# A change to a kernel

A Trainium2 kernel in Tile. Each change is traced through the code before it is run; then its result is given, and at the end why.

## The inputs

From the reference program:

~~~python
D_MODEL = 1024
BATCH = 1
SEQ = 1024
DEPTH = 2
HEAD_DIM = 64
A_Q_HEADS = 8
A_KV_HEADS = 2
A_GROUP = A_Q_HEADS // A_KV_HEADS
WINDOW = 128
BLOCK = 128
B_HEADS = 8
A_WIDTH = A_Q_HEADS * HEAD_DIM
A_KV_WIDTH = A_KV_HEADS * HEAD_DIM
B_WIDTH = B_HEADS * HEAD_DIM
ATTN_WIDTH = A_WIDTH + B_WIDTH
ATTN_SPLITS = (A_WIDTH, A_KV_WIDTH, A_KV_WIDTH, B_WIDTH, B_WIDTH, B_WIDTH, B_HEADS, ATTN_WIDTH)
ATTN_IN = sum(ATTN_SPLITS)
REL_BUCKETS = 32
REL_MAX_EXACT = 16
REL_MAX_DIST = 128
LRU_WIDTH = D_MODEL
LRU_BLOCKS = 8
LRU_BLOCK_W = LRU_WIDTH // LRU_BLOCKS
CONV_WIDTH = 4
LRU_C = 8.0
N_ATTN_LAYERS = (DEPTH + 1) // 2
N_LRU_LAYERS = DEPTH // 2
EPS = 1e-6
kernel_name = "hybrid_swa_fox_rglru_adaln"
_drawn_inputs = setup_inputs
def setup_inputs(seed: int = 0) -> dict:
    key = jax.random.key(seed)
    ks = jax.random.split(key, 22)
    nrm = lambda k, shape, s: jax.random.normal(k, shape, jnp.float32) * s
    a0 = jax.random.uniform(ks[19], (N_LRU_LAYERS, LRU_WIDTH), jnp.float32, 0.9, 0.999) ** (1.0 / LRU_C)
    return {
        "x": nrm(ks[0], (BATCH, SEQ, D_MODEL), 1.0),
        "c": nrm(ks[1], (BATCH, D_MODEL), 1.0),
        "rel_bias": nrm(ks[2], (REL_BUCKETS, A_Q_HEADS), 0.2),
        "norm_g": 1.0 + nrm(ks[3], (DEPTH, D_MODEL), 0.05),
        "ada_w": nrm(ks[4], (DEPTH, D_MODEL, 3 * D_MODEL), 0.3 * D_MODEL ** -0.5),
        "ada_b": nrm(ks[5], (DEPTH, 3 * D_MODEL), 0.02),
        "attn_w_in": nrm(ks[6], (N_ATTN_LAYERS, D_MODEL, ATTN_IN), D_MODEL ** -0.5),
        "attn_sinks": nrm(ks[7], (N_ATTN_LAYERS, A_Q_HEADS), 0.5),
        "attn_b_f": jax.random.uniform(ks[8], (N_ATTN_LAYERS, B_HEADS), jnp.float32, 1.0, 4.0),
        "attn_w_out": nrm(ks[9], (N_ATTN_LAYERS, ATTN_WIDTH, D_MODEL), ATTN_WIDTH ** -0.5),
        "lru_w_in": nrm(ks[10], (N_LRU_LAYERS, D_MODEL, 2 * LRU_WIDTH), D_MODEL ** -0.5),
        "lru_conv_w": nrm(ks[11], (N_LRU_LAYERS, CONV_WIDTH, LRU_WIDTH), CONV_WIDTH ** -0.5),
        "lru_conv_b": nrm(ks[12], (N_LRU_LAYERS, LRU_WIDTH), 0.02),
        "lru_w_a": nrm(ks[13], (N_LRU_LAYERS, LRU_BLOCKS, LRU_BLOCK_W, LRU_BLOCK_W), LRU_BLOCK_W ** -0.5),
        "lru_b_a": nrm(ks[14], (N_LRU_LAYERS, LRU_WIDTH), 0.02),
        "lru_w_x": nrm(ks[15], (N_LRU_LAYERS, LRU_BLOCKS, LRU_BLOCK_W, LRU_BLOCK_W), LRU_BLOCK_W ** -0.5),
        "lru_b_x": nrm(ks[16], (N_LRU_LAYERS, LRU_WIDTH), 0.02),
        "lru_lambda": jnp.log(a0) - jnp.log1p(-a0),
        "lru_w_out": nrm(ks[17], (N_LRU_LAYERS, LRU_WIDTH, D_MODEL), LRU_WIDTH ** -0.5),
        "final_g": 1.0 + nrm(ks[18], (D_MODEL,), 0.05),
    }
def setup_inputs(seed=0):
    import zlib
    import numpy as np
    out = dict(_drawn_inputs(seed))
    spreads = {}
    factors = {'rel_bias': 8.0,
     'norm_g': 7.075,
     'ada_b': 2.854,
     'attn_sinks': 200.0,
     'attn_b_f': 3.761,
     'lru_conv_b': 4.899,
     'lru_b_a': 42.905,
     'lru_b_x': 36.412}
    for name, (base, spread) in spreads.items():
        noise = np.random.default_rng([zlib.crc32(name.encode()), seed]).standard_normal(out[name].shape)
        drawn = base * np.exp(spread * noise) if base else spread * noise
        out[name] = __import__('jax').numpy.asarray(drawn.astype(out[name].dtype))
    for name, factor in factors.items():
        out[name] = (out[name] * factor).astype(out[name].dtype)
    return out
~~~

## The kernel

This version passes the check below. Parts that the changes do not touch are left out, as marked.

~~~python
import math
from contextlib import ExitStack
import numpy as np
import concourse.bass as bass
import concourse.tile as tile
from concourse import mybir
from concourse.masks import make_identity
from concourse._compat import with_exitstack
F32 = mybir.dt.float32
F32R = mybir.dt.float32r
AF = mybir.ActivationFunctionType
ALU = mybir.AluOpType
PSUM = bass.MemoryType.PSUM
P = 128
S = 1024
D = 1024
KT = D // P
HALF = 512
NB = S // P
BIG = 3.0e38
# ... lines 21 to 23 left out
C_CW, C_CB, C_BA, C_BX, C_LAM = 80, 112, 120, 128, 136
NCOL = 144
T_AK, T_AQ, T_GATE, T_BQ, T_BK, T_BV = 0, 1, 5, 13, 17, 21
# ... lines 27 to 48 left out
):
    nc = tc.nc
    act, dve, gp, pe = nc.scalar, nc.vector, nc.gpsimd, nc.tensor
    def copy(out, in_, scale=1.0):
        act.activation(out, in_, AF.Copy, scale=scale)
    def mul(eng, out, a, b):
        eng.tensor_tensor(out=out, in0=a, in1=b, op=ALU.mult)
    def add(eng, out, a, b):
        eng.tensor_tensor(out=out, in0=a, in1=b, op=ALU.add)
    def sub(eng, out, a, b):
        eng.tensor_tensor(out=out, in0=a, in1=b, op=ALU.subtract)
    const = ctx.enter_context(tc.tile_pool(name="const", bufs=1))
    wp = ctx.enter_context(tc.tile_pool(name="wp", bufs=1))
    hl = ctx.enter_context(tc.tile_pool(name="hl", bufs=1))
    dram = ctx.enter_context(tc.tile_pool(name="dram", bufs=1, space=bass.MemoryType.DRAM))
    psA = ctx.enter_context(tc.tile_pool(name="psA", bufs=2, space=PSUM))
    psB = ctx.enter_context(tc.tile_pool(name="psB", bufs=2, space=PSUM))
    def ps_mm(name):
        return psA.tile([P, 512], F32, tag="mm", name=name)
    def ps_s(name):
        return psB.tile([P, 512], F32, tag="s", name=name)
    def ps_t(name):
        return psB.tile([P, 512], F32, tag="t", name=name)
    def hl_tile(slot, name, dt=F32R):
        return hl.tile([P, KT, HALF], dt, tag=f"hl{slot}", name=name)
    def ps_o(name):
        return psA.tile([P, 512], F32, tag="o", name=name)
    ident = const.tile([P, P], F32, name="ident")
    make_identity(nc, ident)
    ones = const.tile([P, P], F32, name="ones")
# ... lines 79 to 83 left out
    nsink = const.tile([P, 8], F32, name="nsink")
# ... lines 85 to 88 left out
    def log1p_exp_neg_abs(out, z, pool, shape, tag):
# ... lines 90 to 101 left out
        mul(dve, c, c, r)
        sub(dve, out, l, c)
    cact = const.tile([P, KT], F32, name="cact")
    ce = const.tile([P, KT], F32, name="ce")
    act.activation(ce, col[:, C_C : C_C + 8], AF.Exp, scale=-1.0)
    dve.tensor_scalar(out=ce, in0=ce, scalar1=1.0, scalar2=None, op0=ALU.add)
    dve.reciprocal(ce, ce)
    mul(dve, cact, ce, col[:, C_C : C_C + 8])
    l0 = ctx.enter_context(ExitStack())
# ... lines 111 to 117 stand in the diff
        t = gyp.tile([P, KT, HALF], F32, tag="gy", name=f"x_{h}")
# ... lines 119 to 127 stand in the diff
                    dve.tensor_scalar(out=acc, in0=ch[:, i], scalar1=cact[:, 0:1], scalar2=None, op0=ALU.mult)
                else:
                    dve.scalar_tensor_tensor(
# ... lines 131 to 136 stand in the diff
                pm[:, 2 * j : 2 * j + 2], acc[:, j * P : (j + 1) * P], ones[:, 0:2], start=True, stop=True,
            )
        pv = pm[:, 0:16].rearrange("p (j two) -> p j two", two=2)[:, :, 0]
        for j0, n, lay, c0 in goes:
            ab = C_AB0 + 24 * lay + c0
            add(dve, mod[:, lay, c0 : c0 + n], pv[:, j0 : j0 + n], col[:, ab : ab + n])
    def scale_of(lay, k0, k1):
        g0 = C_G0 + 8 * lay
        dve.scalar_tensor_tensor(
# ... lines 146 to 160 stand in the diff
        act.activation(y, v, AF.Sqrt)
        dve.reciprocal(y, y)
        mul(dve, t, y, y)
        mul(dve, t, t, v)
        dve.tensor_scalar(out=t, in0=t, scalar1=-0.5, scalar2=1.5, op0=ALU.mult, op1=ALU.add)
        mul(dve, v, y, t)
        vb = pool.tile([P, nt, P], F32, tag=tags[0], name=f"vb_{name}", bufs=2)
        dve.tensor_copy(vb, v.rearrange("p (i two) -> p i two", two=2)[:, :, 0:1].to_broadcast([P, nt, P]))
        prs = ps_t(f"rs_{name}")
        for i in range(nt):
            pe.transpose(prs[:, i * P : (i + 1) * P], vb[:, i], ident)
        rs = pool.tile([P, w], F32, tag=tags[1], name=f"rsb_{name}", bufs=2)
        copy(rs, prs[:, :w])
        return rs
    def modulate(xn, lay, hi, lo, ks):
        for k in ks:
            act.activation(hi[:, k], xn[:, k], AF.Identity, bias=mod[:, lay, k : k + 1], scale=gsc[:, lay, k : k + 1])
            dve.tensor_scalar(
                out=xn[:, k], in0=xn[:, k], scalar1=gsc[:, lay, k : k + 1], scalar2=mod[:, lay, k : k + 1],
# ... lines 180 to 199 stand in the diff
    def split_w(src, shape, name):
        raw = wp.tile(shape, F32, tag="raw", name=f"raw_{name}", bufs=2)
        nc.sync.dma_start(raw, src)
        hi = wp.tile(shape, F32R, tag="whi", name=f"whi_{name}", bufs=4)
        lo = wp.tile(shape, F32R, tag="wlo", name=f"wlo_{name}", bufs=4)
        split(raw, hi, lo)
        return hi, lo
    def load_tile(src, name):
        parts = [split_w(src[:, 4 * i : 4 * i + 4], [P, 4, P], f"{name}_{i}") for i in range(2)]
        return [(parts[k // 4][0][:, k % 4], parts[k // 4][1][:, k % 4]) for k in range(KT)]
    def gemm(ps, w, xhi, xlo, ks=range(KT), first=True, last=True):
        for k in ks:
            whi, wlo = w[k]
            for i, (a, b) in enumerate(((whi, xhi), (wlo, xhi), (whi, xlo))):
                pe.matmul(
                    ps, a, b[:, k], start=(first and k == ks[0] and i == 0), stop=(last and k == ks[-1] and i == 2)
                )
    hh = [hl_tile(2 * h, f"hh_{h}") for h in range(2)]
    hlo = [hl_tile(2 * h + 1, f"hlo_{h}") for h in range(2)]
    def proj(ti, name, use):
        w = load_tile(wt[ti], name)
        for h in range(2):
            ps = ps_mm(f"ps_{name}_{h}")
            gemm(ps, w, hh[h], hlo[h])
            use(h, ps)
    gy = [None, None]
    def use_gate(i, h, ps):
        sg = at.tile([P, HALF], F32, tag="pth", name=f"sg_{i}_{h}")
        act.activation(sg, ps, AF.Sigmoid)
# ... lines 229 to 238 stand in the diff
    def start_weights(ks):
        for i in range(NS):
            raw = wp.tile([P, 4, P], F32, tag="raw", name=f"raws_{i}_{ks[0]}", bufs=2)
# ... lines 242 to 260 stand in the diff
    sw = [[(t[0][:, k], t[1][:, k]) for k in range(KT)] for t in stiles]
    sps = [(ps_mm, ps_s, ps_o)[i // 2](f"pst_{i}") for i in range(NS)]
    for ks in (K0, K1):
        for i in range(NS):
# ... lines 265 to 289 stand in the diff
            for i, (a, b) in enumerate(((hh[h], whi), (hh[h], wlo), (hlo[h], whi))):
                pe.matmul(
                    ps[:, :NV], a[:, k, o : o + P], b[:, k % 4], start=(k == 0 and i == 0),
                    stop=(k == KT - 1 and i == 2),
                )
        for v, c0 in ((va, 0), (vb0, 136)):
            src = ps[:, c0 : c0 + P].rearrange("p (h d) -> p h d", h=2)
            copy(v[:, tb, :, 0:64], src)
            sub(dve, v[:, tb, :, 64:128], src, r32(v[:, tb, :, 0:64]))
        add(dve, z[:, tb], ps[:, 128:136], bfb)
# ... lines 300 to 306 stand in the diff
            pe.transpose(pt[0:8, i * P : (i + 1) * P], lf[:, 4 * q + i], ident)
        for i in range(4):
            b = 4 * q + i
            dve.tensor_tensor_scan(
                out=loc[:, b * P : (b + 1) * P], data0=ones[0:8], data1=pt[0:8, i * P : (i + 1) * P],
                initial=0.0, op0=ALU.mult, op1=ALU.add,
            )
    gd = dram.tile([8, NB, S], F32, name="gd")
    cur = loc
# ... lines 316 to 322 stand in the diff
            dve.tensor_copy(nxt[:, n * P :], cur[:, n * P :])
            cur = nxt
        else:
            loc8 = at.tile([8, NB], F32, tag="loc8", name="loc8", bufs=1)
            dve.tensor_copy(loc8, loc.rearrange("h (n s) -> h n s", n=NB)[:, :, P - 1])
# ... lines 328 to 336 stand in the diff
    add(dve, mrow, pr[0:8, 0:384], mrow)
    rd = dram.tile([8, 384], F32, name="rd")
    nc.scalar.dma_start(rd, mrow)
    flip = at.tile([P, P], F32, tag="rb", name="flip", bufs=2)
    gp.memset(flip, 0.0)
# ... lines 342 to 363 stand in the diff
            for hd, (a, b) in enumerate(((0, 64), (64, 0))):
                copy(q[hd][a : a + 64, o], ps[a : a + 64], scale=-0.125)
                dve.scalar_tensor_tensor(
                    out=q[hd][b : b + 64, o], in0=ps[a : a + 64], scalar=-0.125,
                    in1=r32(q[hd][a : a + 64, o]), op0=ALU.mult, op1=ALU.subtract,
                )
        return use
    def use_k(kh, kl, both):
        def use(h, ps):
            o = slice(h * HALF, (h + 1) * HALF)
            for hd, (a, b) in enumerate(((0, 64), (64, 0))):
                copy(kh[hd][a : a + 64, o], ps[a : a + 64])
                lo = kl[hd][a : a + 64, o]
                sub(dve, lo, ps[a : a + 64], r32(kh[hd][a : a + 64, o]))
                gp.tensor_copy(kh[hd][b : b + 64, o], r32(kh[hd][a : a + 64, o]))
                if both:
                    gp.tensor_copy(kl[hd][b : b + 64, o], r32(lo))
# ... lines 381 to 383 left out
    HI = (slice(0, 64), slice(64, 128))
    def scores(ps, q, hd, n, kh, kl, ks):
        nq = slice(n * P, (n + 1) * P)
        pe.matmul(ps, q[:, nq], kh[:, ks], start=True, stop=False)
        pe.matmul(ps, q[HI[hd], nq], kl[HI[hd], ks], start=False, stop=True)
    def split_t(pt, w, name):
        hi = at.tile([P, HALF], F32R, tag="pth", name=f"pth_{name}")
        lo = at.tile([P, HALF], F32R, tag="ptl", name=f"ptl_{name}")
# ... lines 392 to 405 stand in the diff
        pt = ps_t(f"rbT_{name}")
# ... lines 407 to 450 stand in the diff
                            o[:, r * 256 : (r + 1) * 256], va[:, n - 1 + f, kv],
                            src[:, (f - f0) * 256 : (f - f0 + 1) * 256],
# ... lines 453 to 517 stand in the diff
            copy(t, ps)
            pt = ps_t(f"vT_{name}_{h}")
            for i in range(4):
                pe.transpose(pt[:, i * P : (i + 1) * P], t[:, i * P : (i + 1) * P], ident)
            for hd in range(2):
                src = pt.rearrange("p (t h d) -> p t h d", t=4, h=2)[:, :, hd]
                o = v[:, 4 * h : 4 * h + 4, hd]
                copy(o[:, :, 0:64], src)
                sub(dve, o[:, :, 64:128], src, r32(o[:, :, 0:64]))
        return use
    kha = [t4("KH", f"kha_{i}", F32R) for i in range(2)]
    kla = [t4("KL", f"kla_{i}", F32R, bufs=2) for i in range(2)]
    proj(T_AK, "ak", use_k(kha, kla, True))
    qs = qtiles("aq_0")
    proj(T_AQ, "aq_0", use_q(qs, "aq_0"))
    def proj_b(p):
        q = qtiles(f"bq_{p}")
        proj(T_BQ + p, f"bq_{p}", use_q(q, f"bq_{p}"))
        kh = [t4("KH", f"khb_{p}_{i}", F32R) for i in range(2)]
        kl = t4("KL", f"klb_{p}", F32R, bufs=2)
        proj(T_BK + p, f"bk_{p}", use_k(kh, [kl, kl], False))
        if p == 0:
            v = vb0
        else:
# ... lines 542 to 549 stand in the diff
        else:
# ... lines 551 to 559 stand in the diff
    def residual(xn, ps, lay, e):
        dve.scalar_tensor_tensor(
            out=xn, in0=ps, scalar=mod[:, lay, 16 + e : 17 + e], in1=xn, op0=ALU.mult, op1=ALU.add
        )
    def square_sum(sqa, xn, e, pool, name):
        if e == 0:
            act.activation(sqa, xn, AF.Square)
# ... lines 567 to 573 stand in the diff
    for ti in range(KT - 1):
        split_act(ti, 0, yh[0], yl[0])
    for e in range(KT):
        nc.sync.dma_start(x1[0][:, e], xT[:, 0, e])
        w = load_tile(wo0[e], f"o0a_{e}")
        ps = ps_mm(f"ps_o0a_{e}")
        gemm(ps, w, yh[0], yl[0], range(KT - 1))
        residual(x1[0][:, e], ps, 0, e)
    split_act(KT - 1, 0, yh[0], yl[0])
    l0a.close()
    l0b = ctx.enter_context(ExitStack())
# ... lines 585 to 592 stand in the diff
        a, b = (hl_tile(slots[i], f"h1{'hl'[i]}_{h}") for i in range(2))
        modulate(t, 1, a, b, range(KT))
        h1h.append(a)
        h1l.append(b)
    yl.append(xp.tile([P, KT, HALF], F32R, tag="yl1", name="yl_1", bufs=1))
    for ti in range(KT):
        split_act(ti, 1, yh[1], yl[1])
    raw = xp.tile([P, KT, P], F32, tag="w7", name="w7_raw", bufs=1)
    nc.sync.dma_start(raw, wo0.rearrange("e p k c -> p e k c")[:, :, KT - 1])
    w7 = [xp.tile([P, KT, P], F32R, tag=f"w7{i}", name=f"w7_{i}", bufs=1) for i in range(2)]
    split(raw, *w7)
    sqa = xp.tile([P, HALF], F32, tag="sqa", name="sqa_0", bufs=2)
    for e in range(KT):
        ps = ps_s(f"ps_o0b_{e}")
        gemm(ps, {KT - 1: (w7[0][:, e], w7[1][:, e])}, yh[0], yl[0], range(KT - 1, KT))
# ... lines 608 to 617 stand in the diff
        gemm(ps, w, yh[1], yl[1])
# ... lines 619 to 624 stand in the diff
    l1 = ctx.enter_context(ExitStack())
    y1p = ctx.enter_context(tc.tile_pool(name="y1p", bufs=1, reuse_waits="tile"))
    rp = l1.enter_context(tc.tile_pool(name="rp", bufs=1, reuse_waits="tile"))
# ... lines 628 to 632 left out
    add(dve, sp, sp, nl)
    nsp = const.tile([P, KT], F32, name="nsp")
    dve.tensor_scalar(out=nsp, in0=sp, scalar1=-8.0, scalar2=None, op0=ALU.mult)
# ... lines 636 to 652 stand in the diff
    def use_x(c):
        xr = xrs[c] = rt("xr", c, w=S + 3, bufs=2)
        xc = xcs[c] = rt("xc", c, bufs=2)
        gp.memset(xr[:, 0:3], 0.0)
        def use(h, ps):
            o = h * HALF
            copy(xr[:, 3 + o : 3 + o + HALF], ps)
            act.activation(
                xc[:, o : o + HALF], ps, AF.Identity, bias=col[:, C_CB + c : C_CB + c + 1],
                scale=col[:, C_CW + 24 + c : C_CW + 25 + c],
            )
        return use
    def recurrence(c):
# ... lines 666 to 675 left out
        for src, cb, t in ((wa, C_BA, "r"), (wx, C_BX, "i")):
            whi, wlo = split_w(src[:, c], [P, P], f"w{t}_{c}")
# ... lines 678 to 687 left out
        act.activation(th, r, AF.Tanh, scale=sp[:, c : c + 1])
        act.activation(a_, r, AF.Exp, scale=nsp[:, c : c + 1])
        act.activation(a2, a_, AF.Square)
        dve.scalar_tensor_tensor(out=th, in0=a2, scalar=1.0, in1=th, op0=ALU.add, op1=ALU.mult)
        act.activation(th, th, AF.Sqrt, bias=tiny)
# ... lines 693 to 695 left out
        dve.tensor_tensor_scan(out=hs_, data0=a_, data1=i_, initial=0.0, op0=ALU.mult, op1=ALU.add)
    def use_g(c):
        def use(h, ps):
            hs = slice(h * HALF, (h + 1) * HALF)
            sg = rp.tile([P, HALF], F32, tag="sg", name=f"sg_r{c}_{h}", bufs=2)
            act.activation(sg, ps, AF.Sigmoid)
            mul(dve, sg, ps, sg)
            mul(gp, sg, sg, hss[c][:, hs])
# ... lines 704 to 724 stand in the diff
            residual(xn[:, e], ps[:, :tw], 1, e)
# ... lines 726 to 732 stand in the diff
                nc.sync.dma_start(outT[:, h, e - 1 : e + 1, o : o + tw], xn[:, e - 1 : e + 1])
def _buckets(n):
    n = np.arange(n, dtype=np.int32)
    nf = np.maximum(n, 1).astype(np.float32)
    large = 16 + (np.log(nf / np.float32(16)) / np.float32(math.log(128 / 16)) * np.float32(16)).astype(np.int32)
    return np.where(n < 16, n, np.minimum(large, 31))
# ... lines 739 to 766 left out
        "wl": tiles(f["lru_w_in"][0]),
        "wa": f["lru_w_a"][0].transpose(1, 0, 2),
        "wx": f["lru_w_x"][0].transpose(1, 0, 2),
        "wo1": tiles(f["lru_w_out"][0]),
# ... lines 771 to 777 left out
def kernel(**inputs):
# ... lines 779 to 782 left out
    args = [
# ... lines 784 to 792 left out
~~~

## The check

Each version is built for the chip and then run in the instruction-level simulator with its race detector on. The run must end, and the outputs must be finite and agree with the reference within bounds. A version can fail by a data race, a semaphore race, a deadlock, NaN or inf, wrong values, a read of memory that it has not written, or a refusal by the build. The simulator fills memory that was never written with NaN and refuses most reads of bytes that still belong to an earlier tile. Tile gives a tile its slot at its first write; tiles of one tag take their slots in the order in which the code first writes them, while other ready work may be reordered; a deadlock over slots is found when the kernel is built. The race detector takes semaphore waits and drains, with what follows from them, as order. Queue order serves between TensorE's matmuls and transposes, except in the row-tile case below; on another engine it does not order a compute instruction's write after an earlier compute instruction's read, whatever the distance. It also counts as data races, when nothing orders them, two engines on one PSUM bank and 32-partition quadrant, reads included; two matmuls from different row tiles of one tiling mode into one bank and quadrant; and two Pool instructions in which different Q7 cores both read or both write the same 16 partitions, the cores being counted from each operand's start partition. A wait on an engine's compute instruction covers its earlier compute instructions. Most reads of SBUF or PSUM bytes last written under another tensor's name are refused, padding included.

## Change 1, to the kernel above

~~~diff
--- before.py
+++ after.py
@@ -111,7 +111,10 @@
     gyp = l0.enter_context(tc.tile_pool(name="gyp", bufs=2, reuse_waits="tile"))
     l0a = ctx.enter_context(ExitStack())
     at = l0a.enter_context(tc.tile_pool(name="at", bufs=2, reuse_waits="tile"))
-    def t4(tag, name, dt=F32, bufs=3):
+    NP = 4
+    BUFS = {"P": NP, "Q": 4, "KH": 3, "KL": 2}
+    def t4(tag, name, dt=F32, bufs=None):
+        bufs = bufs or BUFS[tag]
         return at.tile([P, 1024], dt, tag=tag, name=name, bufs=bufs)
     xh = []
     for h in range(2):
@@ -119,9 +122,9 @@
         xh.append(t)
     mod = const.tile([P, 2, 24], F32, name="mod")
     gsc = const.tile([P, 2, KT], F32, name="gsc")
-    def modulation(lo, acc, ring_tag, ring, goes):
+    def modulation(lo, acc, ring_tag, ring, bufs):
         for k in range(0, KT, ring):
-            ch = at.tile([P, ring, 1024], F32, tag=ring_tag, name=f"ada_{lo}_{k}", bufs=2 if ring > 1 else 3)
+            ch = at.tile([P, ring, 1024], F32, tag=ring_tag, name=f"ada_{lo}_{k}", bufs=bufs)
             nc.sync.dma_start(ch, ada[:, k : k + ring, lo : lo + 1024])
             for i in range(ring):
                 if k + i == 0:
@@ -131,6 +134,7 @@
                         out=acc, in0=ch[:, i], scalar=cact[:, k + i : k + i + 1], in1=acc,
                         op0=ALU.mult, op1=ALU.add,
                     )
+    def mod_sum(lo, acc, goes):
         pm = ps_t(f"mod_{lo}")
         for j in range(8):
             pe.matmul(
@@ -146,15 +150,14 @@
             out=gsc[:, lay, k0:k1], in0=mod[:, lay, 8 + k0 : 8 + k1], scalar=1.0, in1=col[:, g0 + k0 : g0 + k1],
             op0=ALU.add, op1=ALU.mult,
         )
-    def rstd_of(sq, w, pool, tags, name):
+    def square_sums(psq, sq, w, first, last):
+        for i in range(w // P):
+            pe.matmul(
+                psq[:, 2 * i : 2 * i + 2], sq[:, i * P : (i + 1) * P], ones[:, 0:2],
+                start=first and i == 0, stop=last and i == w // P - 1, skip_group_check=True,
+            )
+    def rstd_of(psq, w, pool, tags, name):
         nt = w // P
-        psq = ps_t(f"psq_{name}")
-        for i in range(nt):
-            for n, part in enumerate(sq):
-                pe.matmul(
-                    psq[:, 2 * i : 2 * i + 2], part[:, i * P : (i + 1) * P], ones[:, 0:2],
-                    start=(n == 0), stop=(n == len(sq) - 1),
-                )
         v, y, t = (pool.tile([P, 8], F32, tag=f"n{c}", name=f"n{c}_{name}", bufs=2) for c in "vyt")
         v, y, t = v[:, : 2 * nt], y[:, : 2 * nt], t[:, : 2 * nt]
         dve.tensor_scalar(out=v, in0=psq[:, 0 : 2 * nt], scalar1=1.0 / D, scalar2=EPS, op0=ALU.mult, op1=ALU.add)
@@ -180,20 +183,16 @@
                 op0=ALU.mult, op1=ALU.add,
             )
             sub(gp if k % 4 == 3 else dve, lo[:, k], xn[:, k], r32(hi[:, k]))
-    def norm_in(h):
-        sqs = []
+    def rstd_in(h):
+        psq = ps_t(f"psq_n0_{h}")
         for k in range(KT):
-            i = k % 2
-            if k < 2:
-                sqs.append(at.tile([P, HALF], F32, tag="pth", name=f"sqa_{h}_{i}"))
-                act.activation(sqs[i], xh[h][:, k], AF.Square)
-            else:
-                sq = at.tile([P, HALF], F32, tag="ptl", name=f"sq_{h}_{k}")
-                act.activation(sq, xh[h][:, k], AF.Square)
-                add(gp, sqs[i], sqs[i], sq)
-        rs = rstd_of(sqs, HALF, at, ("ptl", "pth"), f"n0_{h}")
+            sq = at.tile([P, HALF], F32, tag="pth", name=f"sq_{h}_{k}")
+            act.activation(sq, xh[h][:, k], AF.Square)
+            square_sums(psq, sq, HALF, k == 0, k == KT - 1)
+        return rstd_of(psq, HALF, at, ("ptl", "pth"), f"n0_{h}")
+    def norm_in(h, rs):
         for k in range(KT):
-            mul(gp if h == 0 or k % 2 else dve, xh[h][:, k], xh[h][:, k], rs)
+            mul(gp if (k + h) % 2 else dve, xh[h][:, k], xh[h][:, k], rs)
     def split(raw, hi, lo):
         copy(hi, raw)
         sub(gp, lo, raw, r32(hi))
@@ -229,10 +228,9 @@
         mul(dve, gy[h][:, i], ps, sg)
     NS = 5
     K0, K1 = range(0, 4), range(4, 8)
-    wtags = ["KH", "KH", "KH", "Q", "Q", "Q", "KL", "KL", "P", "P"]
-    wbufs = {"KH": 3, "Q": 3, "KL": 2, "P": 3}
+    wtags = ["KH", "KH", "KH", "Q", "Q", "Q", "Q", "KL", "KL", "P"]
     stiles = [
-        tuple(t4(wtags[i + 5 * c], f"ws_{i}_{c}", F32R, wbufs[wtags[i + 5 * c]]).rearrange("p (k e) -> p k e", k=KT)
+        tuple(t4(wtags[i + 5 * c], f"ws_{i}_{c}", F32R).rearrange("p (k e) -> p k e", k=KT)
               for c in range(2))
         for i in range(NS)
     ]
@@ -242,19 +240,25 @@
             o = slice(ks[0], ks[-1] + 1)
             nc.sync.dma_start(raw, wt[T_GATE + i][:, o])
             split(raw, stiles[i][0][:, o], stiles[i][1][:, o])
-    for i in range(2):
-        nc.sync.dma_start(xh[0][:, 4 * i : 4 * i + 4], xT[:, 0, 4 * i : 4 * i + 4])
-    norm_in(0)
-    modulation(0, t4("G", "acc_0", bufs=2), "V", 2, [(0, 4, 0, 0), (4, 4, 0, 8)])
+    for i in range(4):
+        nc.sync.dma_start(xh[0][:, 2 * i : 2 * i + 2], xT[:, 0, 2 * i : 2 * i + 2])
+    acc = t4("P", "acc_0", bufs=NP)
+    modulation(0, acc, "V", 2, 2)
+    rs = rstd_in(0)
+    norm_in(0, rs)
+    mod_sum(0, acc, [(0, 4, 0, 0), (4, 4, 0, 8)])
     scale_of(0, 0, 4)
     modulate(xh[0], 0, hh[0], hlo[0], K0)
     start_weights(K0)
-    modulation(1024, t4("G", "acc_1", bufs=2), "V", 2, [(0, 4, 0, 4), (4, 4, 0, 12)])
+    acc = t4("P", "acc_1", bufs=NP)
+    modulation(1024, acc, "V", 2, 2)
+    mod_sum(1024, acc, [(0, 4, 0, 4), (4, 4, 0, 12)])
     scale_of(0, 4, 8)
     modulate(xh[0], 0, hh[0], hlo[0], K1)
     start_weights(K1)
-    nc.sync.dma_start(xh[1], xT[:, 1])
-    norm_in(1)
+    for i in range(4):
+        nc.sync.dma_start(xh[1][:, 2 * i : 2 * i + 2], xT[:, 1, 2 * i : 2 * i + 2])
+    norm_in(1, rstd_in(1))
     modulate(xh[1], 0, hh[1], hlo[1], range(KT))
     gy[0] = gyp.tile([P, KT, HALF], F32, tag="gy", name="gy_0")
     gy[1] = gyp.tile([P, KT, HALF], F32, tag="gy", name="gy_1")
@@ -265,25 +269,28 @@
             gemm(sps[i], sw[i], hh[0], hlo[0], ks, first=(ks == K0), last=(ks == K1))
             if ks == K1:
                 use_gate(i, 0, sps[i])
-    for i in range(NS):
-        ps = ps_mm(f"pst1_{i}")
-        gemm(ps, sw[i], hh[1], hlo[1])
-        use_gate(i, 1, ps)
     def vtile(name):
         return at.tile([P, NB, 2, P], F32R, tag="V", name=name, bufs=2)
+    def start_rest():
+        for i in range(NS):
+            ps = ps_mm(f"pst1_{i}")
+            gemm(ps, sw[i], hh[1], hlo[1])
+            use_gate(i, 1, ps)
     NV = 264
     va, vb0 = vtile("va"), vtile("vb0")
     z = at.tile([P, NB, 8], F32, tag="fz", name="fz", bufs=1)
     wvs = []
     for i in range(2):
-        raw = at.tile([P, 4, NV], F32, tag="P", name=f"wvr_{i}", bufs=3)
+        raw = at.tile([P, 4, NV], F32, tag="P", name=f"wvr_{i}", bufs=NP)
         nc.sync.dma_start(raw, wv[:, 4 * i : 4 * i + 4])
         whi = at.tile([P, 4, NV], F32R, tag="KH", name=f"wvh_{i}", bufs=3)
-        wlo = at.tile([P, 4, NV], F32R, tag="Q", name=f"wvl_{i}", bufs=3)
+        wlo = at.tile([P, 4, NV], F32R, tag="Q", name=f"wvl_{i}", bufs=4)
         split(raw, whi, wlo)
         wvs.append((whi, wlo))
     for tb in range(NB):
         h, o = tb // 4, (tb % 4) * P
+        if tb == 4:
+            start_rest()
         ps = ps_mm(f"ps_v_{tb}")
         for k in range(KT):
             whi, wlo = wvs[k // 4]
@@ -300,7 +307,7 @@
     lf = at.tile([P, NB, 8], F32, tag="lf", name="lf", bufs=1)
     log1p_exp_neg_abs(lf, z, at, [P, NB, 8], "sp")
     dve.scalar_tensor_tensor(out=lf, in0=z, scalar=0.0, in1=lf, op0=ALU.min, op1=ALU.subtract)
-    loc = at.tile([8, S], F32, tag="P", name="loc", bufs=3)
+    loc = at.tile([8, S], F32, tag="P", name="loc", bufs=NP)
     for q in range(2):
         pt = ps_t(f"lfT_{q}")
         for i in range(4):
@@ -316,7 +323,7 @@
     for n in range(NB):
         e = (n + 1) * P
         if n:
-            nxt = at.tile([8, S], F32, tag="P", name=f"cur_{n}", bufs=3)
+            nxt = at.tile([8, S], F32, tag="P", name=f"cur_{n}", bufs=NP)
             dve.tensor_scalar(
                 out=nxt[:, : n * P], in0=cur[:, : n * P], scalar1=loc8[:, n - 1 : n], scalar2=None, op0=ALU.subtract
             )
@@ -328,9 +335,9 @@
         nc.sync.dma_start(gd[:, n, :e], cur[:, :e])
     rbt = at.tile([32, 8], F32, tag="rbt", name="rbt", bufs=1)
     nc.scalar.dma_start(rbt, rel_bias)
-    oht = at.tile([32, 384], F32, tag="rb", name="oht", bufs=2)
+    oht = at.tile([32, 384], F32, tag="ptl", name="oht")
     nc.scalar.dma_start(oht, onehot)
-    mrow = at.tile([8, 384], F32, tag="tmp", name="mrow")
+    mrow = at.tile([8, 384], F32, tag="ptl", name="mrow")
     nc.scalar.dma_start(mrow, maskrow)
     pr = ps_t("relrow")
     pe.matmul(pr[0:8, 0:384], rbt, oht, start=True, stop=True)
@@ -342,22 +349,27 @@
     gp.affine_select(
         out=flip, in_=flip, pattern=[[1, P]], compare_op=ALU.not_equal, fill=1.0, base=1 - P, channel_multiplier=1
     )
+    later = []
+    for i, goes in enumerate(((0, 16), (1, 0), (1, 8), (1, 16))):
+        acc = t4("KL" if i < 2 else "Q", f"acc_{i + 2}")
+        modulation(2048 + 1024 * i, acc, "P", 1, NP)
+        later.append((2048 + 1024 * i, acc, [(0, 8, *goes)]))
+        if i + NS < KT:
+            proj(T_GATE + i + NS, f"gate_{i}", lambda h, ps, i=i: use_gate(i + NS, h, ps))
+    for args in later:
+        mod_sum(*args)
+    scale_of(1, 0, KT)
     bias = []
     for q in range(2):
-        t = t4("P", f"skew_{q}").rearrange("p (h j) -> p h j", h=4)
+        t = t4("KH", f"skew_{q}").rearrange("p (h j) -> p h j", h=4)
         base = rd[4 * q : 4 * q + 4]
         nc.scalar.dma_start(t, bass.AP(base.tensor, base.offset, [[1, P], [384, 4], [1, 256]]))
-        bq_ = at.tile([P, 4, 256], F32, tag="G", name=f"bias_{q}")
+        bq_ = t4("P", f"bias_{q}").rearrange("p (h j) -> p h j", h=4)
         for i in range(2):
             pb = ps_t(f"bias_{q}_{i}")
             pe.matmul(pb, flip, t[:, 2 * i : 2 * i + 2], start=True, stop=True)
             copy(bq_[:, 2 * i : 2 * i + 2], pb)
         bias.append(bq_)
-    for i in range(NS, KT):
-        proj(T_GATE + i, f"gate_{i}", lambda h, ps, i=i: use_gate(i, h, ps))
-    for i, goes in enumerate(((0, 16), (1, 0), (1, 8), (1, 16))):
-        modulation(2048 + 1024 * i, t4("KH", f"acc_{i + 2}"), "P", 1, [(0, 8, *goes)])
-    scale_of(1, 0, KT)
     def use_q(q, name):
         def use(h, ps):
             o = slice(h * HALF, (h + 1) * HALF)
@@ -392,14 +404,15 @@
         copy(hi[:, :w], pt[:, :w])
         sub(dve, lo[:, :w], pt[:, :w], r32(hi[:, :w]))
         return hi, lo
-    def finish(o, rs, ti, j, name):
+    def gather(o, y, hd, j):
+        a, b = ((0, 64), (64, 0))[hd]
+        tmp = at.tile([P, 2, P], F32, tag="tmp", name="tmp")
+        copy(tmp[a : a + 64], o[b : b + 64])
+        add(dve, y[a : a + 64, 2 * j : 2 * j + 2], o[a : a + 64], tmp[a : a + 64])
+    def finish(y, rs, ti, j, name):
         h, off = (2 * j) // 4, (2 * j % 4) * P
         g = gy[h][:, ti, off : off + 256]
-        tmp = at.tile([P, 2, P], F32, tag="tmp", name=f"tmp_{name}")
-        y = at.tile([P, 2, P], F32, tag="yr", name=f"yr_{name}")
-        for hd, (a, b) in enumerate(((0, 64), (64, 0))):
-            copy(tmp[a : a + 64], o[hd][b : b + 64])
-            add(dve, y[a : a + 64], o[hd][a : a + 64], tmp[a : a + 64])
+        rs = rs[:, 2 * j : 2 * j + 2]
         dve.reciprocal(rs, rs)
         rb = at.tile([P, 2, 2, 64], F32, tag="rb", name=f"rb_{name}")
         gp.tensor_copy(rb, rs.unsqueeze(3).to_broadcast([P, 2, 2, 64]))
@@ -407,44 +420,53 @@
         for r in range(2):
             pe.transpose(pt[:, r * P : (r + 1) * P], rb[:, r].rearrange("p a b -> p (a b)"), ident)
         mul(dve, g, pt[:, 0:256], g)
-        mul(gp, g, g, y.rearrange("p a b -> p (a b)"))
-    def attend_a(p, q, kh, kl):
+        mul(gp, g, g, y[:, 2 * j : 2 * j + 2].rearrange("p a b -> p (a b)"))
+    def heads_out(name):
+        y = t4("yr", f"y_{name}", bufs=1).rearrange("p (n q) -> p n q", n=NB)
+        rs = at.tile([P, NB, 2], F32, tag="rs", name=f"rs_{name}")
+        return y, rs
+    def unit_a(p, j, q, kh, kl, y, rs):
         kv = p // 2
-        for j in range(4):
-            o = ps_o(f"oA_{p}_{j}")
-            rs = at.tile([P, 2, 2], F32, tag="rs", name=f"rsA_{p}_{j}")
+        pr_ = t4("P", f"pA_{p}_{j}")[:, : 4 * 256].rearrange("p (r h k) -> p r h k", r=2, h=2)
+        sk = at.tile([P, 2, 2], F32, tag="sk", name=f"skA_{p}_{j}")
+        def s1():
             for r in range(2):
                 n = 2 * j + r
                 nm = f"A_{p}_{n}"
                 ps = ps_s(f"s{nm}")
-                pr_ = at.tile([P, 2, 258], F32, tag="P", name=f"p{nm}", bufs=3)
                 mn = at.tile([P, 2], F32, tag="mn", name=f"mn{nm}")
                 k0 = max(n - 1, 0) * P
                 c0 = 0 if n else P
-                gp.tensor_copy(pr_[:, :, 256:257], nsink[:, 2 * p : 2 * p + 2].unsqueeze(2))
                 for hd in range(2):
                     hx = 2 * p + hd
                     sc = ps[:, hd * 256 : (hd + 1) * 256]
                     scores(sc, q[hd], hd, n, kh[kv], kl[kv], slice(k0, k0 + 256))
                     dve.tensor_tensor_reduce(
-                        out=pr_[:, hd, c0:256], in0=sc[:, 0 : 256 - c0], in1=bias[hx // 4][:, hx % 4, c0:256],
+                        out=pr_[:, r, hd, c0:256], in0=sc[:, 0 : 256 - c0], in1=bias[hx // 4][:, hx % 4, c0:256],
                         op0=ALU.add, op1=ALU.min, scale=1.0, scalar=nsink[:, hx : hx + 1],
                         accum_out=mn[:, hd : hd + 1],
                     )
                     act.activation(
-                        pr_[:, hd, c0:257], pr_[:, hd, c0:257], AF.Exp, bias=mn[:, hd : hd + 1], scale=-1.0,
-                        accum_out=rs[:, r, hd : hd + 1],
+                        pr_[:, r, hd, c0:256], pr_[:, r, hd, c0:256], AF.Exp, bias=mn[:, hd : hd + 1], scale=-1.0,
+                        accum_out=rs[:, n, hd : hd + 1],
                     )
+                sub(gp, sk[:, r], mn, nsink[:, 2 * p : 2 * p + 2])
+            act.activation(sk, sk, AF.Exp)
+            add(gp, rs[:, 2 * j : 2 * j + 2], rs[:, 2 * j : 2 * j + 2], sk)
+        def s2():
+            o = ps_o(f"oA_{p}_{j}")
+            for r in range(2):
+                n = 2 * j + r
+                nm = f"A_{p}_{n}"
                 pt = ps_t(f"pt{nm}")
                 f0 = 0 if n else 1
                 for f in range(f0, 2):
                     for hd in range(2):
                         pe.transpose(
                             pt[:, ((f - f0) * 2 + hd) * P : ((f - f0) * 2 + hd + 1) * P],
-                            pr_[:, hd, f * P : (f + 1) * P], ident,
+                            pr_[:, r, hd, f * P : (f + 1) * P], ident,
                         )
-                w = (2 - f0) * 256
-                hi, lo = split_t(pt, w, nm)
+                hi, lo = split_t(pt, (2 - f0) * 256, nm)
                 for f in range(f0, 2):
                     for i, src in enumerate((hi, lo)):
                         pe.matmul(
@@ -453,65 +475,68 @@
                             start=(f == f0 and i == 0), stop=(f == 1 and i == 1),
                         )
             ov = o.rearrange("p (r h q) -> p r h q", r=2, h=2)
-            finish([ov[:, :, 0], ov[:, :, 1]], rs, p, j, f"A_{p}_{j}")
+            for hd in range(2):
+                gather(ov[:, :, hd], y, hd, j)
+        def s3():
+            finish(y, rs, p, j, f"A_{p}_{j}")
+        return s1, s2, s3
     def pieces(n):
         e = (n + 1) * P
         if e <= 512:
             return [(0, max(e, 256), e)]
         a = (e // P + 1) // 2 * P
         return [(0, a, a), (a, e, e)]
-    def attend_b(p, q, kh, kl, v):
-        for j in range(4):
-            o = ps_o(f"oB_{p}_{j}")
-            rs = at.tile([P, 2, 2], F32, tag="rs", name=f"rsB_{p}_{j}")
-            for hd in range(2):
-                hx = 2 * p + hd
-                prs = []
-                for r in range(2):
-                    n = 2 * j + r
-                    e = (n + 1) * P
-                    nm = f"B_{hx}_{n}"
-                    g = t4("G", f"g{nm}", bufs=2)
-                    row = gd[hx, n, :e]
-                    nc.sync.dma_start(g[:, :e], row.partition_broadcast(P))
-                    gp.affine_select(
-                        out=g[:, n * P : e], in_=g[:, n * P : e], pattern=[[-1, P]], compare_op=ALU.is_ge,
-                        fill=BIG, base=0, channel_multiplier=1,
+    def unit_b(p, hd, j, q, kh, kl, v, y, rs):
+        hx = 2 * p + hd
+        prs = []
+        def s1():
+            for r in range(2):
+                n = 2 * j + r
+                e = (n + 1) * P
+                nm = f"B_{hx}_{n}"
+                pr_ = t4("P", f"p{nm}")
+                prs.append(pr_)
+                nc.sync.dma_start(pr_[:, :e], gd[hx, n, :e].partition_broadcast(P))
+                gp.affine_select(
+                    out=pr_[:, n * P : e], in_=pr_[:, n * P : e], pattern=[[-1, P]], compare_op=ALU.is_ge,
+                    fill=BIG, base=0, channel_multiplier=1,
+                )
+                mn = at.tile([P, 2], F32, tag="mn", name=f"mn{nm}")
+                for i, (a, b, bu) in enumerate(pieces(n)):
+                    ps = ps_s(f"s{nm}_{i}")
+                    scores(ps[:, : b - a], q[hd], hd, n, kh[hd], kl[hd], slice(a, b))
+                    dve.tensor_tensor_reduce(
+                        out=pr_[:, a:bu], in0=ps[:, : bu - a], in1=pr_[:, a:bu], op0=ALU.add, op1=ALU.min,
+                        scale=1.0, scalar=BIG if i == 0 else mn[:, 0:1], accum_out=mn[:, i : i + 1],
                     )
-                    pr_ = t4("P", f"p{nm}")
-                    mn = at.tile([P, 2], F32, tag="mn", name=f"mn{nm}")
-                    for i, (a, b, bu) in enumerate(pieces(n)):
-                        ps = ps_s(f"s{nm}_{i}")
-                        scores(ps[:, : b - a], q[hd], hd, n, kh[hd], kl[hd], slice(a, b))
-                        dve.tensor_tensor_reduce(
-                            out=pr_[:, a:bu], in0=ps[:, : bu - a], in1=g[:, a:bu], op0=ALU.add, op1=ALU.min,
-                            scale=1.0, scalar=BIG if i == 0 else mn[:, 0:1], accum_out=mn[:, i : i + 1],
+                act.activation(
+                    pr_[:, :e], pr_[:, :e], AF.Exp, bias=mn[:, i : i + 1], scale=-1.0,
+                    accum_out=rs[:, n, hd : hd + 1],
+                )
+        def s2():
+            o = ps_o(f"oB_{hx}_{j}")
+            for mg in range(j + 1):
+                nm = f"B_{hx}_{j}_{mg}"
+                pt = ps_t(f"pt{nm}")
+                where, w = [], 0
+                for m in (2 * mg, 2 * mg + 1):
+                    r0 = 1 if m == 2 * j + 1 else 0
+                    where.append((m, r0, w))
+                    for r in range(r0, 2):
+                        pe.transpose(pt[:, w : w + P], prs[r][:, m * P : (m + 1) * P], ident)
+                        w += P
+                hi, lo = split_t(pt, w, nm)
+                for m, r0, w0 in where:
+                    for i, src in enumerate((hi, lo)):
+                        pe.matmul(
+                            o[:, r0 * P : 256], v[:, m, hd], src[:, w0 : w0 + (2 - r0) * P],
+                            start=(m == 0 and i == 0), stop=(m == 2 * j + 1 and i == 1),
                         )
-                    act.activation(
-                        pr_[:, :e], pr_[:, :e], AF.Exp, bias=mn[:, i : i + 1], scale=-1.0,
-                        accum_out=rs[:, r, hd : hd + 1],
-                    )
-                    prs.append(pr_)
-                for mg in range(j + 1):
-                    nm = f"B_{hx}_{j}_{mg}"
-                    pt = ps_t(f"pt{nm}")
-                    where, w = [], 0
-                    for m in (2 * mg, 2 * mg + 1):
-                        r0 = 1 if m == 2 * j + 1 else 0
-                        where.append((m, r0, w))
-                        for r in range(r0, 2):
-                            pe.transpose(pt[:, w : w + P], prs[r][:, m * P : (m + 1) * P], ident)
-                            w += P
-                    hi, lo = split_t(pt, w, nm)
-                    for m, r0, w0 in where:
-                        for i, src in enumerate((hi, lo)):
-                            pe.matmul(
-                                o[:, hd * 256 + r0 * P : (hd + 1) * 256], v[:, m, hd],
-                                src[:, w0 : w0 + (2 - r0) * P],
-                                start=(m == 0 and i == 0), stop=(m == 2 * j + 1 and i == 1),
-                            )
-            ov = o.rearrange("p (h r q) -> p h r q", r=2, h=2)
-            finish([ov[:, 0], ov[:, 1]], rs, 4 + p, j, f"B_{p}_{j}")
+            gather(o[:, 0:256].rearrange("p (r q) -> p r q", r=2), y, hd, j)
+        def s3():
+            if hd:
+                finish(y, rs, 4 + p, j, f"B_{p}_{j}")
+        return s1, s2, s3
     def use_v(v, name):
         def use(h, ps):
             t = at.tile([P, HALF], F32, tag="ptl", name=f"vt_{name}_{h}")
@@ -542,8 +567,16 @@
             v = vtile(f"vb{p}")
             proj(T_BV + p - 1, f"bv_{p}", use_v(v, f"bv_{p}"))
         return q, kh, [kl, kl], v
+    waiting = []
+    def step(unit):
+        waiting.append(unit)
+        for i in range(3):
+            if len(waiting) > i and waiting[-1 - i]:
+                waiting[-1 - i][i]()
     for p in range(4):
-        attend_a(p, qs, kha, kla)
+        yo, rso = heads_out(f"A_{p}")
+        for j in range(4):
+            step(unit_a(p, j, qs, kha, kla, yo, rso))
         if p < 3:
             qs = qtiles(f"aq_{p + 1}")
             proj(T_AQ + p + 1, f"aq_{p + 1}", use_q(qs, f"aq_{p + 1}"))
@@ -551,9 +584,14 @@
             nxt = proj_b(0)
     for p in range(4):
         now = nxt
-        attend_b(p, *now)
+        yo, rso = heads_out(f"B_{p}")
+        for hd in range(2):
+            for j in range(4):
+                step(unit_b(p, hd, j, *now, yo, rso))
         if p < 3:
             nxt = proj_b(p + 1)
+    step(None)
+    step(None)
     def split_act(ti, h, hi, lo):
         copy(hi[:, ti], gy[h][:, ti])
         sub(gp, lo[:, ti], gy[h][:, ti], r32(hi[:, ti]))
@@ -567,7 +605,7 @@
         else:
             sq = pool.tile([P, xn.shape[-1]], F32, tag="sq", name=f"sq_{name}_{e}", bufs=2)
             act.activation(sq, xn, AF.Square)
-            add(gp, sqa, sqa, sq)
+            add(dve, sqa, sqa, sq)
     yh, yl = [hl_tile(0, "yh_0")], [hl_tile(1, "yl_0")]
     x1 = [hl_tile(2, "x1_0", F32)]
     yh.append(hl_tile(3, "yh_1"))
@@ -585,8 +623,12 @@
     xp = l0b.enter_context(tc.tile_pool(name="xp0", bufs=2, reuse_waits="tile"))
     x1d = dram.tile([P, 2, KT, HALF], F32, name="x1d")
     h1h, h1l = [], []
+    def norm_sums(sqa, w, name):
+        psq = ps_t(f"psq_{name}")
+        square_sums(psq, sqa, w, True, True)
+        return psq
     def next_norm(h, x, sqa, slots):
-        rs = rstd_of([sqa], HALF, xp, ("vb", "rsb"), f"n1_{h}")
+        rs = rstd_of(norm_sums(sqa, HALF, f"n1_{h}"), HALF, xp, ("vb", "rsb"), f"n1_{h}")
         t = xp.tile([P, KT, HALF], F32, tag="xn", name=f"xn_{h}", bufs=1)
         for k in range(KT):
             mul(gp if k % 2 else dve, t[:, k], x[:, k], rs)
@@ -608,10 +650,11 @@
         residual(x1[0][:, e], ps, 0, e)
         nc.sync.dma_start(x1d[:, 0, e], x1[0][:, e])
         square_sum(sqa, x1[0][:, e], e, xp, "o0_0")
-    next_norm(0, x1[0], sqa, (0, 1))
     x1.append(xp.tile([P, KT, HALF], F32, tag="x1", name="x1_1", bufs=1))
-    sqa = xp.tile([P, HALF], F32, tag="sqa", name="sqa_1", bufs=2)
+    sqa0, sqa = sqa, xp.tile([P, HALF], F32, tag="sqa", name="sqa_1", bufs=2)
     for e in range(KT):
+        if e == 1:
+            next_norm(0, x1[0], sqa0, (0, 1))
         nc.sync.dma_start(x1[1][:, e], xT[:, 1, e])
         w = load_tile(wo0[e], f"o0c_{e}")
         ps = ps_mm(f"ps_o0c_{e}")
@@ -619,6 +662,16 @@
         residual(x1[1][:, e], ps, 0, e)
         nc.sync.dma_start(x1d[:, 1, e], x1[1][:, e])
         square_sum(sqa, x1[1][:, e], e, xp, "o0_1")
+    turn = [0]
+    def ps_1(name):
+        turn[0] += 1
+        return (ps_mm, ps_o)[turn[0] % 2](name)
+    def proj1(ti, name, h, w, ps=None):
+        ps = ps or ps_1(f"ps_{name}_{h}")
+        gemm(ps, w, h1h[h], h1l[h])
+        return ps
+    w01 = [load_tile(wl[c], f"lx_{c}") for c in range(2)]
+    ps01 = [proj1(c, f"lx_{c}", 0, w01[c]) for c in range(2)]
     next_norm(1, x1[1], sqa, (2, 3))
     l0b.close()
     l0.close()
@@ -636,17 +689,10 @@
     dve.tensor_scalar(out=sp, in0=sp, scalar1=8.0, scalar2=None, op0=ALU.mult)
     y1h = y1p.tile([P, KT, S], F32R, name="y1h")
     y1l = y1p.tile([P, KT, S], F32R, name="y1l")
-    turn = [0]
-    def ps_1(name):
-        turn[0] += 1
-        return (ps_mm, ps_o)[turn[0] % 2](name)
-    def proj1(tis, uses, names):
-        ws = [load_tile(wl[ti], nm) for ti, nm in zip(tis, names)]
+    def proj_l(ti, name, use, eng=None):
+        w = load_tile(wl[ti], name)
         for h in range(2):
-            for w, use, nm in zip(ws, uses, names):
-                ps = ps_1(f"ps_{nm}_{h}")
-                gemm(ps, w, h1h[h], h1l[h])
-                use(h, ps)
+            use(h, proj1(ti, name, h, w))
     def rt(tag, c, dt=F32, w=S, bufs=1):
         return rp.tile([P, w], dt, tag=tag, name=f"{tag}_r{c}", bufs=bufs)
     xrs, xcs, hss = {}, {}, {}
@@ -704,21 +750,33 @@
             copy(y1h[:, c, hs], sg)
             sub(gp, y1l[:, c, hs], sg, r32(y1h[:, c, hs]))
         return use
-    proj1([0, 1], [use_x(0), use_x(1)], ["lx_0", "lx_1"])
+    for c in range(2):
+        use = use_x(c)
+        use(0, ps01[c])
+        use(1, proj1(c, f"lx_{c}", 1, w01[c]))
     for c in range(KT):
         recurrence(c)
         if c + 2 < KT:
-            proj1([c + 2], [use_x(c + 2)], [f"lx_{c + 2}"])
-        proj1([8 + c], [use_g(c)], [f"lg_{c}"])
+            proj_l(c + 2, f"lx_{c + 2}", use_x(c + 2))
+        proj_l(8 + c, f"lg_{c}", use_g(c))
     l1.close()
     xp = ctx.enter_context(tc.tile_pool(name="xp1", bufs=2, reuse_waits="tile"))
+    wout = []
     for t0, tw in ((0, 512), (512, 256), (768, 256)):
         h, o = t0 // HALF, t0 % HALF
         ts = slice(t0, t0 + tw)
         xn = xp.tile([P, KT, tw], F32, tag="xn", name=f"x2_{t0}")
         sqa = xp.tile([P, tw], F32, tag="sqa", name=f"sqa2_{t0}")
         for e in range(KT):
-            w = load_tile(wo1[e], f"o1_{t0}_{e}")
+            if t0 == 0:
+                if e % 4 == 0:
+                    wr = [hl.tile([P, 4, KT, P], F32R, tag=f"hl{e // 2 + i}", name=f"wo1_{e}_{i}") for i in range(2)]
+                    wout += [[t[:, c] for t in wr] for c in range(4)]
+                for c in range(2):
+                    raw = wp.tile([P, 4, P], F32, tag="raw", name=f"rawo_{e}_{c}", bufs=2)
+                    nc.sync.dma_start(raw, wo1[e][:, 4 * c : 4 * c + 4])
+                    split(raw, *(t[:, 4 * c : 4 * c + 4] for t in wout[e]))
+            w = [tuple(t[:, k] for t in wout[e]) for k in range(KT)]
             nc.sync.dma_start(xn[:, e], x1d[:, h, e, o : o + tw])
             ps = ps_1(f"ps_o1_{t0}_{e}")
             gemm(ps[:, :tw], w, y1h[:, :, ts], y1l[:, :, ts])
@@ -726,7 +784,7 @@
             square_sum(sqa, xn[:, e], e, xp, f"o1_{t0}")
         for e in range(KT):
             act.activation(xn[:, e], xn[:, e], AF.Copy, scale=col[:, C_FG + e : C_FG + e + 1])
-        rs = rstd_of([sqa], tw, xp, ("vb", "rsb"), f"n2_{t0}")
+        rs = rstd_of(norm_sums(sqa, tw, f"n2_{t0}"), tw, xp, ("vb", "rsb"), f"n2_{t0}")
         for e in range(KT):
             mul(gp if e % 3 == 2 else dve, xn[:, e], xn[:, e], rs)
             if e % 2:
~~~

### Trace

1. Hunks in the diff's order.
   - `BUFS` sets P 4, Q 4, KH 3 and KL 2 as defaults for `t4`.
   - `modulation` is cut in two. `mod_sum` takes the matmuls into a "t" PSUM tile.
   - `square_sums` and `rstd_of` now accumulate on PE over k, and the `norm_in` split changes its tags and engines.
   - `wtags` are redistributed over KH, Q, KL and P.
   - The `acc_0` and `acc_1` tiles move from G to P, and the x loads are cut into four.
   - The second-half gate loop becomes `start_rest()`, called at `tb == 4` inside the V loop. It touches tag "mm" and the KH, Q, KL and P weights.
   - `wvl` has 4 bufs, and `loc` and `cur_n` use NP. `oht` and `mrow` move to ptl.
   - The later modulations interleave with the gate projections, with accs in KL and Q. Skew tiles go to KH and bias tiles to P.
   - `gather`, `finish`, `heads_out`, `unit_a`, `unit_b` and `step` form a three-stage pipeline with y in "yr" (1 buf).
   - `square_sum` adds on DVE, `norm_sums` is added, and `next_norm(0)` is delayed to `e == 1`.
   - `proj1` is reshaped with `w01` and `ps01`. Output weights are kept in the `hl` slots.

2. `t4` calls without a count: tags used are P, Q, KH and KL, all in `BUFS`. The "yr" call passes `bufs=1`. No lookup fails, and this closes.

3. Space: P and Q each gain a slot of 4*264*4 = 4224 bytes, so +8448. G loses 2*4096 = 8192. "yr" goes from 2*1024 to 4096, so +2048. "tmp" drops from 1536 to 1024 per slot and "rb" likewise, so -2048 over the four. rs grows by under 100 bytes and sk is tiny. The net growth is a few hundred bytes in `at`. The full total cannot be formed from the printed lines.

4. `square_sums` for the input norm: at k=0 `start=first and i == 0` is true only for i=0. On this chip that flag clears the written bits of the whole 2 KiB bank over the quadrants written (the Trainium skill, "PSUM — Partial Sum Buffer"). Columns 2..7 then find clear bits at k=0 and overwrite. At k=1..7 all four groups accumulate. Setting start for each i would have been harmless only with i as the outer loop; the new form suits the k-outer loop. Values close, and `skip_group_check=True` is passed for the group check.

5. Start weights: `wtags[i + 5 * c]`. For c=0, i=0..4: KH, KH, KH, Q, Q. For c=1: Q, Q, KL, KL, P. So the counts are KH 3 of 3, Q 4 of 4, KL 2 of 2, and P 1 of 4. `ws_0_0`, `ws_1_0` and `ws_2_0` fill KH. `ws_3_0`, `ws_4_0`, `ws_0_1` and `ws_1_1` fill Q. First writes come in `start_weights(K0)`. `acc_0` and `acc_1` pass through P beside `ws_4_1`, at most 3 live, so that part closes.

6. Who reads the ws tiles last? The first-half loop `gemm(sps[i], sw[i], hh[0], hlo[0], ks, ...)` reads all ten. The second half is `gemm(ps, sw[i], hh[1], hlo[1])`, now inside `start_rest`. It runs in code order at `if tb == 4: start_rest()`. So none of the ten can be released until its `pst1_i` gemm has run.

7. The next claimants of those tags stand before the tb loop:
   `whi = at.tile([P, 4, NV], F32R, tag="KH", name=f"wvh_{i}", bufs=3)`
   `wlo = at.tile([P, 4, NV], F32R, tag="Q", name=f"wvl_{i}", bufs=4)`
   followed by `split(raw, whi, wlo)`. For i=0, `wvh_0` is first written by the copy in `split`. It needs a KH slot, and all three are held by `ws_0_0`, `ws_1_0` and `ws_2_0`. The earliest to come free is `ws_0_0`, after the `pst1_0` gemm. `wvl_0` needs a Q slot, and all four are held. The first Q release is `ws_0_1`, also after `pst1_0`.

8. Can `pst1_0` run ahead of the V projection, since other ready work may be reordered? Its operands are ready: `hh[1]` and `hlo[1]` come from `modulate(xh[1], ...)`, which needs nothing from V. Its output, though, is `ps_mm(f"pst1_{i}")`, tag "mm" with 2 bufs. The V loop takes the same tag: `ps = ps_mm(f"ps_v_{tb}")`. Code order of first writes in "mm" is:
   - `pst_0`, `pst_1`
   - `ps_v_0`, `ps_v_1`, `ps_v_2`, `ps_v_3`
   - `pst1_0`, ..., `pst1_4`
   - `ps_v_4`, ...

   Tiles of one tag are first written in that order, so `pst1_0` may not be first written before `ps_v_0`.

9. Can `ps_v_0` be written without `wvh_0`? Its first matmul has k=0, i=0 with `b[:, k % 4]` where b is `whi = wvs[0][0]`, which is `wvh_0`. It cannot. The cycle is therefore:
   - `wvh_0` waits for a KH slot, held by `ws_0_0`.
   - `ws_0_0` waits for its reader, the `pst1_0` gemm.
   - `pst1_0` waits its turn in "mm" behind `ps_v_0` to `ps_v_3`.
   - `ps_v_0` waits for `wvh_0`.

   Each link is a printed line, and the engine timing has no part in it.

10. Does an early release break the ring? The first-half loop does not finish any `sw` tile, since `start_rest` reads all i in 0..4. Nor does a spare KH slot exist: `bufs=3` stands in both the map and the wvh call. In the old code, the second-half loop stood before `wvs`. There `pst1_0..4` came ahead of `ps_v_0` in "mm", and the KH tiles were released before `wvh_0` needed one. The move reverses exactly that order.

11. Attention pipeline: "yr" has one buffer. At the second unit of head group p+1, `step` runs s2(p+1,0), which first writes the new y, before s3(p,3), which reads the old one. Does this lock too? s3 needs a "t" slot, rb and rs. The "t" tiles of s2 ahead of it are drained by `split_t`, whose products go to `o`, and none of that needs y. The blocked `add` can stand aside while s3 finishes and frees y. This inversion resolves because no shared tag puts s3 behind the blocked write.

12. P in the pipeline: `unit_b` writes 2 P tiles in s1 while the previous unit holds 2, a total of 4 = NP. In `unit_a`, 2 bias tiles plus two pr tiles make 4. V: `va` is last read in the first step of the B loop, before `vb1` is written in `proj_b(1)`. These close.

13. Sink term: the old column gave exp(mn - nsink). The new `sub(gp, sk[:, r], mn, nsink...)` with `AF.Exp` gives the same, added to rs before `finish` inverts it. In `wout`, a tile [P, 4, KT, P] holds 4096 elements, the same as [P, KT, HALF]. Both close.

14. Weighing: the one fault found is the cycle of steps 7 to 9 over KH (and Q in the same way) and "mm". It holds on every schedule that keeps first writes in order within a tag. The inverted "yr" order is the other risk, and it resolves. The forecast is that the build's slot allocation finds `wvh_0` unable to obtain a slot and reports a deadlock.

Verdict before the run: it deadlocks (chance of passing: 4 in 100).

### Result

The version deadlocked.

~~~text
DeadlockException: Deadlock detected!
Tile wvh_0_571 (needed by I-573, InstActivation from kernel.py::53) is waiting for a slot of tag 'KH' of pool 'at' (bufs=3); all of that tag's slots are held by ws_0_0_108, ws_1_0_110, ws_2_0_112.
Tile x1_0_5798 (needed by I-5814, InstDMACopy from kernel.py::615) is waiting for a slot of tag 'hl2' of pool 'hl' (bufs=1); all of that tag's slots are held by hh_1_105.
Tile raw_ak_0_1411 (needed by I-1412, InstDMACopy from kernel.py::201) is waiting for a slot of tag 'raw' of pool 'wp' (bufs=2); all of that tag's slots are held by raw_gate_2_0_1255, raw_gate_2_1_1261.
Tile whi_gate_2_0_1257 (needed by I-1259, InstActivation from kernel.py::53) is waiting for a slot of tag 'whi' of pool 'wp' (bufs=4); all of that tag's slots are held by whi_gate_0_0_1071, whi_gate_0_1_1077, whi_gate_1_0_1164, whi_gate_1_1_1170.
If the tiles on a line above must be live at the same time, raise bufs= for their tag or give some of them another tag.
  line 846, in kernel: with tile.TileContext(nc) as tc:
~~~

## Trying a fix

Steps 7 to 9 found it: `wvh_0_571` waits for 'KH' (bufs=3), held by `ws_0_0_108`, `ws_1_0_110` and `ws_2_0_112`. Freeing two KH and two Q slots cures it; the eight idle whi and wlo slots hold four start tiles as halves, without adding space.

~~~diff
--- before.py
+++ after.py
@@ -229,10 +229,13 @@
     NS = 5
     K0, K1 = range(0, 4), range(4, 8)
-    wtags = ["KH", "KH", "KH", "Q", "Q", "Q", "Q", "KL", "KL", "P"]
-    stiles = [
-        tuple(t4(wtags[i + 5 * c], f"ws_{i}_{c}", F32R).rearrange("p (k e) -> p k e", k=KT)
-              for c in range(2))
-        for i in range(NS)
-    ]
+    wtags = ["KH", "Q", "Q", "KL", "KL", "P"]
+    def start_halves(i, c):
+        if i < 2:
+            return [
+                wp.tile([P, 4, P], F32R, tag=("whi", "wlo")[c], name=f"ws_{i}_{c}_{m}", bufs=4) for m in range(2)
+            ]
+        t = t4(wtags[i - 2 + 3 * c], f"ws_{i}_{c}", F32R).rearrange("p (k e) -> p k e", k=KT)
+        return [t[:, 0:4], t[:, 4:8]]
+    stiles = [tuple(start_halves(i, c) for c in range(2)) for i in range(NS)]
     def start_weights(ks):
         for i in range(NS):
@@ -240,5 +243,5 @@
             o = slice(ks[0], ks[-1] + 1)
             nc.sync.dma_start(raw, wt[T_GATE + i][:, o])
-            split(raw, stiles[i][0][:, o], stiles[i][1][:, o])
+            split(raw, stiles[i][0][ks[0] // 4], stiles[i][1][ks[0] // 4])
     for i in range(4):
         nc.sync.dma_start(xh[0][:, 2 * i : 2 * i + 2], xT[:, 0, 2 * i : 2 * i + 2])
@@ -263,5 +266,5 @@
     gy[0] = gyp.tile([P, KT, HALF], F32, tag="gy", name="gy_0")
     gy[1] = gyp.tile([P, KT, HALF], F32, tag="gy", name="gy_1")
-    sw = [[(t[0][:, k], t[1][:, k]) for k in range(KT)] for t in stiles]
+    sw = [[(t[0][k // 4][:, k % 4], t[1][k // 4][:, k % 4]) for k in range(KT)] for t in stiles]
     sps = [(ps_mm, ps_s, ps_o)[i // 2](f"pst_{i}") for i in range(NS)]
     for ks in (K0, K1):
~~~

The start tiles now hold KH 1 of 3, Q 2 of 4, KL 2, P 1, whi 4 and wlo 4. Both V weight pairs fit beside them, so `ps_v_0` to `ps_v_3` run, then `pst1_0` to `pst1_4` free the rest before the next gate load needs whi or wlo. No tag grows. The risks are the never-reached attention pipeline, especially the single yr slot, and the space total, which step 3 left open. Chance of passing: 73 in 100.

The patched version passed the check.

The pass confirms that the slot cycle is gone and that the tag totals fit. The patch cures it: `start_rest()` stays at `tb == 4`, with no order added among the V and gate matmuls. It gives up an overlap, since the `gate_0` and `gate_1` weights can take whi and wlo slots only as `pst1_0` and `pst1_1` finish with them. The patched version was not run on a chip.

## Why change 1 failed

The check's own rule, that tiles of one tag are first written in code order, decides, together with the release: a slot frees only after its tile's last use, here its last reader. A tile may therefore not wait for a slot whose last reader queues, in another tag, behind that tile's own reader. Before the change the second-half gate loop stood ahead of the V weights, so its turn in "mm" came first and the start tiles could be released.

On a chip. The build stops while the instructions are being ordered, so no program exists and nothing reaches a chip.

The trace in hindsight. The forecast was right, and by the reported cause. Steps 6 to 9 decided it, with step 8 giving the link through "mm" that the message does not print. Recounted, the KH 3, Q 4, KL 2, P 1 split, the order of first writes and the sum of step 3 hold.

Step 2 ("tags used are P, Q, KH and KL") and the removal of G in step 3 rest partly on left-out lines, `qtiles` among them. The Q shortage of step 7 follows from the code, not from the message.

The patched version keeps the one-buffer "yr" and four P slots and enlarges no tag. Its pass agrees with steps 11 and 12, and shows that the space whose total step 3 left open is enough.

To carry over. When the last reader of tiles that fill a tag is moved later, past the tag's next claimants, check whether that reader's own output tile queues, in another tag, behind a tile that needs the claimant.
